# A change to a kernel

A Trainium2 kernel in raw Bass. Each change is traced through the code before it is run; then its result is given, and at the end why.

## The inputs

From the reference program:

~~~python
D_MODEL = 1024
BATCH = 1
SEQ = 512
DEPTH = 1
MIX_WIDTH = D_MODEL
NSA_WIDTH = MIX_WIDTH // 2
NSA_HEAD_DIM = 64
NSA_HEADS = NSA_WIDTH // NSA_HEAD_DIM
NSA_KV_HEADS = 2
NSA_GROUP = NSA_HEADS // NSA_KV_HEADS
NSA_KV_WIDTH = NSA_KV_HEADS * NSA_HEAD_DIM
CMP_STRIDE = 16
CMP_BLOCK = 2 * CMP_STRIDE
CMP_HIDDEN = 4 * NSA_HEAD_DIM
SEL_BLOCK = 64
N_SELECT = 16
WINDOW = 512
Q_BLOCK = 128
FORCED_SCORE = 1.0e4
MLSTM_WIDTH = MIX_WIDTH - NSA_WIDTH
MLSTM_HEADS = 4
MLSTM_V_DIM = MLSTM_WIDTH // MLSTM_HEADS
MLSTM_QK_DIM = MLSTM_V_DIM // 2
MLSTM_QK_WIDTH = MLSTM_HEADS * MLSTM_QK_DIM
MLSTM_CHUNK = 64
CONV_WIDTH = 4
REL_BUCKETS = 32
REL_MAX_DISTANCE = 128
MEM_TOKENS = 256
XATTN_HEADS = 4
XATTN_HEAD_DIM = D_MODEL // XATTN_HEADS
D_FF = -(-8 * D_MODEL // (3 * 256)) * 256
NORM_EPS = 1e-6
NEG_INF = -1.0e30
IN_WIDTH = sum(IN_SIZES)
IN_OFFSETS = tuple(int(o) for o in np.cumsum(IN_SIZES)[:-1])
DEPTH_2 = 2
N_A = DEPTH_2 // 2
N_B = DEPTH_2 - N_A
N_HEADS = 16
def setup_inputs(seed=0):
    out = dict(first_inputs(seed))
    for name, value in second_inputs(seed + 1).items():
        if name != "x":
            out[name + "_2"] = value
    return out
def setup_inputs(seed=0):
    import zlib
    import numpy as np
    out = dict(_drawn_inputs(seed))
    spreads = {}
    factors = {'cmp_pos_k': 8.0,
     'cmp_pos_v': 6.615,
     'conv_b': 5.522,
     'mlstm_norm': 3.57,
     'mix_norm_post': 3.404,
     'xattn_norm_pre': 4.263,
     'mem_norm': 2.747,
     'xattn_norm_post': 4.194,
     'ffn_norm_pre': 3.757,
     'ffn_norm_post': 5.925,
     'ffn1_norm_2': 8.0,
     'mix_norm_2': 8.0,
     'ffn2_norm_2': 8.0,
     'conv_b_pw1_2': 59.51,
     'conv_b_dw_2': 53.205,
     'conv_ln_g_2': 45.592,
     'conv_ln_b_2': 64.0,
     'conv_b_pw2_2': 61.584,
     'kv_norm_2': 26.468,
     'final_norm_2': 8.698}
    for name, (base, spread) in spreads.items():
        noise = np.random.default_rng([zlib.crc32(name.encode()), seed]).standard_normal(out[name].shape)
        drawn = base * np.exp(spread * noise) if base else spread * noise
        out[name] = __import__('jax').numpy.asarray(drawn.astype(out[name].dtype))
    for name, factor in factors.items():
        out[name] = (out[name] * factor).astype(out[name].dtype)
    return out
~~~

## The kernel

This version passes the check below. Parts that the changes do not touch are left out, as marked.

~~~python
import concourse.bass as bass
import numpy as np
from concourse import mybir
from contextlib import ExitStack
P = 128
D, S, MEM, DFF = 1024, 512, 256, 2816
HALF = 256
KC = D // P
FC = DFF // P
TB = S // P
DH = 64
NCMP = S // 16 - 1
GW = 2 * NCMP + 2
TAPS = 31
PAD = TAPS - 1
PIECES = [(c, 0, S) for c in range(KC - 1)] + [(KC - 1, h * S // 2, S // 2) for h in range(2)]
SHARES = [(7, 11, 13)] * (KC - 2) + [(10, 8, 13)] + [(13, 6, 12), (13, 8, 10)]
# ... lines 18 to 36 left out
ML_ROW = 2 * S + 2 * P
# ... lines 38 to 50 left out
UNIT = KC * P
RING = 4
# ... lines 53 to 55 left out
CONV_UNITS = {"gu0": 12, "gu1": 12, "dn1": KC, "gu2": 8, "dn2": KC, "gu3": 0, "dn3": KC, "gu4": 8}
PAIRS = [(n, (2 * FC - c) // 2 if n[0] == "g" else KC // 2) for n, c in CONV_UNITS.items()]
SLABS = ("dn1", "dn2", "dn3")
TAIL = {"dn1": "dt1", "dn2": "dt2", "dn3": "dt3"}
LEAD_CHUNKS, TAIL_AT = 8, 16
TAIL_CHUNKS = FC - TAIL_AT
# ... lines 62 to 66 left out
BLOCK = 4 * P
# ... lines 68 to 74 left out
STAGES = [("in", 32, 24), ("out", 8, 8), ("xkv", 16, 16), ("xq", 8, 8), ("xo", 8, 8),
          ("gu0", 44, 12), ("dn0", 24, 8), ("gu1", 44, 12), ("dn1", 16, 16), ("dt1", 8, 8), ("pw1", 16, 16),
          ("pw2", 8, 8), ("gu2", 44, 8), ("dn2", 16, 16), ("dt2", 8, 8), ("kv", 16, 16), ("gu3", 44, 0),
          ("dn3", 16, 16), ("dt3", 8, 8), ("q", 8, 8), ("o", 8, 8), ("gu4", 44, 8), ("dn4", 24, 8)]
OPERANDS = [("mix", 8), ("cmp", 2), ("nsa", 4), ("ml", 4), ("mem", 8), ("xq", 8), ("xo", 8),
            ("gu0", 16), ("gu1", 16), ("pw1", 8), ("pw2", 2 * len(LN_GROUPS)), ("gu2", 8), ("kv", 8),
            ("q", 8), ("o", 8), ("gu4", 8)]
WHOLE = {"post_x": 4, "post_ffn": 7}
NORMS = [("mix", 8, 7, 1), ("mem", 8, 9, 1), ("post_mix", 8, 9, 1), ("xq", 8, 0, 1), ("post_x", 12, 13, 2), ("gu0", 0, 0, 1),
         ("post_ffn", 9, 10, 2), ("gu1", 0, 0, 1), ("pw1", 8, 9, 1), ("ln_0", 0, 0, 2), ("ln_1", 0, 0, 2), ("gu2", 8, 9, 1),
         ("kv", 8, 9, 1), ("q", 8, 9, 1), ("gu4", 8, 9, 1), ("final", 9, 8, 2)]
# ... lines 86 to 88 left out
GU_BANKS = {"gu0": ((1, 2, 3, 4), (0, 5, 6, 7), (4, 5, 6, 7)), "gu1": ((0, 1, 2, 3), (4, 5, 6, 7), (4, 5, 6, 7)),
            "gu2": ((0, 1, 2, 3), (4, 5, 6, 7)), "gu4": ((0, 1, 2, 3), (4, 5, 6, 7))}
# ... lines 91 to 98 left out
def starts(sizes):
    found, at = {}, 0
    for name, size, *_ in sizes:
        found[name], at = at, at + size
    return found, at
U0, UNITS = starts(STAGES)
B0, _ = starts([(n, b) for n, _, b in STAGES])
UEND = {n: U0[n] + k for n, k, _ in STAGES}
BEND = {n: B0[n] + b for n, _, b in STAGES}
R0, _ = starts(OPERANDS)
SQ0, _ = starts([(n, sq) for n, sq, _, _ in NORMS])
# ... lines 110 to 115 stand in the diff
PARTED0, _ = starts([(f, LEAD_CHUNKS + TAIL_CHUNKS if f"dn{f}" in SLABS else FC) for f in range(5)])
SPLIT0, _ = starts([(n, NPAIRS[n] // 2 - 1 if n in NPAIRS else 0) for n, _, _ in STAGES])
NORM, _ = starts([(n, stats) for n, _, _, stats in NORMS])
# ... lines 119 to 128 left out
        self.eng, self.sem, self.base, self.n = eng, sem, 0, 0
# ... lines 130 to 142 left out
def block_program(nc, t, out):
    f32, f32r = mybir.dt.float32, mybir.dt.float32r
    ALU, ACT, AX = mybir.AluOpType, mybir.ActivationFunctionType, mybir.AxisListType
    mult, add, sub, amax, amin = ALU.mult, ALU.add, ALU.subtract, ALU.max, ALU.min
    ctx = ExitStack()
    with ctx:
        def held(stack):
            return lambda name, width, dt=f32: stack.enter_context(nc.sbuf_tensor(name, [P, width], dt))
        sb = held(ctx)
        def sem(name):
            return ctx.enter_context(nc.semaphore(name))
        def dram(name, shape):
            return nc.dram_tensor(name, shape, f32).ap()
        with ExitStack() as h:
            w_raw, s_raw = held(h)("w_raw", RING * UNIT), held(h)("s_raw", RING * UNIT)
# ... lines 158 to 181 left out
        with ExitStack() as ph:
# ... lines 183 to 186 left out
            qk, mo, gsb = p("qk", 4 * S), p("mo", 4 * S), p("gsb", S)
            gate, kc = p("gate", TB * 24), p("k_cmp", NCMP + 1)
            ml_col = p("ml_col", 2 * 4 * TB)
            cmp_h, cmp_w2, gbias = p("cmp_h", 4 * GW), p("cmp_w2", 4 * DH), p("gbias", 2)
            with ExitStack() as q:
# ... lines 192 to 199 left out
                onehot, r_bias = qk[:, 0:S + 8], mo[:, 0:HBM_BIAS]
# ... lines 201 to 204 left out
            with ExitStack() as q:
                p2 = held(q)
                decay, weight_sum = p2("decay", 4 * ML_ROW), p2("weight_sum", 4 * S)
# ... lines 208 to 232 left out
        stab_dram = dram("ml_stabilizer", (4, S))
# ... lines 234 to 251 left out
        conv_in, gates_in, gates_turned = (sem(n) for n in ("conv_in", "gates_in", "gates_turned"))
        gathered, hid_bias, hid_act, cmp_proj, cmp_out = (sem(n) for n in ("gathered", "hid_bias", "hid_act", "cmp_proj", "cmp_out"))
# ... lines 254 to 261 stand in the diff
        c_half, c_half_out = sem("c_half"), sem("c_half_out")
        c_glu, c_diag, c_pe, c_taps, c_product_made, c_product_used, c_conv, c_cent, c_norm, c_acc_made, c_sq, c_sums = (
            sem("c_" + n) for n in ("glu", "diag", "pe", "taps", "product_made", "product_used", "conv", "cent", "norm", "acc_made",
# ... lines 265 to 269 left out
        mix_r_made, mix_spread, xq_summed = sem("mix_r_made"), sem("mix_spread"), sem("xq_summed")
        s_v, s_vout, s_qk, s_kept, s_taken, s_scan, s_wt, s_turned, s_wT_made, s_pv, s_const = (
            sem("st_" + n) for n in ("v", "vout", "qk", "kept", "taken", "scan", "wt", "turned", "wT_made", "pv", "const"))
# ... lines 273 to 280 stand in the diff
            at = (s % 4) * 2 * S + half * S
            return n_p[:, at:at + n]
        def nsa_col(kind, s, half):
# ... lines 284 to 288 left out
        def stick_pair(tile, slot, n, row=S, at=0):
            return tile[:, slot * 2 * row:(slot + 1) * 2 * row].rearrange("p (h n) -> p h n", n=row)[:, :, at:at + n]
        def cut(tile, k, w=S):
            return tile[:, bass.ds(k * w, w)]
        def col(name, c=0):
            return vec[:, bass.ds(c + VEC[name], 1)]
# ... lines 295 to 298 left out
        ml_rows = [sq[0:4, 0:S], g_raw[0:4, 0:S], sq[0:4, S:2 * S], acc[0:4, :], t0[0:4, :], t1[0:4, :]]
        stab, stab_masked = ml_space[:, 12 * S:16 * S], ml_space[:, 4 * S:8 * S]
        def ml_decay(i, half):
            pair, kb = ML_ITEMS[i]
            at = (2 * pair + half) * ML_ROW + ML_AT[kb]
            return decay[:, at:at + S - kb * P]
        def ml_both(i):
            pair, kb = ML_ITEMS[i]
            both_rows = decay[:, 2 * pair * ML_ROW:(2 * pair + 2) * ML_ROW].rearrange("p (h n) -> p h n", n=ML_ROW)
# ... lines 308 to 355 left out
        def block_of(tile, s, b, n=1):
            at = 2 * s * UNIT + b * BLOCK
            return tile[:, at:at + n * BLOCK]
# ... lines 359 to 419 left out
        def _(sp):
            def load_x(i):
                sp.dma_start(cut(x, i, 2 * S), t["x"][:, 2 * i:2 * i + 2].rearrange("p c n -> p (c n)")).then_inc(x_in[i], 16)
            load_x(0)
            sp.dma_start(vec[:], t["vectors"]).then_inc(vec_in, 16)
            def load(slot, src, q):
                u = 4 * q + slot
                if not (isinstance(q, int) and u < RING):
                    sp.wait_ge(w_lo_made, u - 3)
                width = src.shape[-1]
                sp.dma_start(w_raw[:, slot * UNIT:slot * UNIT + width], src).then_inc(raw_in[slot], 16)
            def flat(w):
                return w.rearrange("u p k n -> u p (k n)")
            def stage(name, w):
                w = flat(w)
                q0 = U0[name] // RING
                for it in rounds(sp, w.shape[0] // RING):
                    for j in range(RING):
                        load(j, w[bass.ds(RING * it + j, 1)].rearrange("u p n -> (u p) n"), q0 + it)
            def stage_pairs(name, w):
                w = flat(w)
                n0 = CONV_UNITS[name]
                def block(u):
                    return w[bass.ds(u, 1)].rearrange("u p n -> (u p) n")
                for u in range(n0 + 4):
                    load(u % RING, block(u), (U0[name] + u) // RING)
                def load_pairs(it):
                    for s in range(2):
                        g, u = PAIR0[name] + 2 * it + s, n0 + 4 * it + 2 * s
                        gate, up = block(u), block(u + 1)
                        sp.wait_ge(w_lo_made, U0[name] + u - 2)
# ... lines 451 to 456 stand in the diff
                        sp.dma_start(block_of(w_raw, s, 2), up[:, 0:BLOCK]).then_inc(raw_in[2 * s + 1], 16)
                for it in range(1, NPAIRS[name] // 2):
                    load_pairs(it)
            def stage_down(name, w, pairs):
                w = flat(w)
                q0 = U0[name] // RING
                g_end = PAIR0[pairs] + NPAIRS[pairs]
                for it in rounds(sp, KC // 4, peel=1):
                    for j in range(12):
                        if isinstance(it, int) and it == 0 and j < RING:
                            sp.wait_ge(pair_used, 6 * (g_end - 2 + j // 2) + 4 + j % 2)
                        k0, kn = DN_KS[j % 3]
                        src = w[bass.ds(4 * it + j // 3, 1), :, k0 * P:(k0 + kn) * P].rearrange("u p n -> (u p) n")
                        load(j % RING, src, q0 + 3 * it + j // RING)
            def stage_slabs(name, w, pairs):
# ... lines 472 to 474 left out
                def behind(pairs, j):
                    sp.wait_ge(pair_used, 6 * (PAIR0[pairs] + NPAIRS[pairs] - 2 + j // 2) + 4 + j % 2)
# ... lines 477 to 480 left out
                for p in (2, 3):
                    s, g, u = p % 2, PAIR0[name] + p, KC + 2 * p
                    first, second = part(2 * p, 1), part(2 * p + 1, 1)
                    sp.wait_ge(w_lo_made, U0[name] + u - 2)
                    sp.dma_start(block_of(w_raw, s, 3), second[:, BLOCK:2 * BLOCK]).then_inc(raw_in[2 * s + 1], 16)
                    sp.wait_ge(pair_used, 6 * (g - 2) + 1)
                    sp.dma_start(block_of(w_raw, s, 0), first[:, 0:BLOCK]).then_inc(raw_in[2 * s], 16)
                    sp.wait_ge(pair_used, 6 * (g - 2) + 4)
                    sp.dma_start(block_of(w_raw, s, 1), first[:, BLOCK:2 * BLOCK]).then_inc(raw_in[2 * s], 16)
                    sp.wait_ge(pair_used, 6 * (g - 2) + 5)
                    sp.dma_start(block_of(w_raw, s, 2), second[:, 0:BLOCK]).then_inc(raw_in[2 * s + 1], 16)
# ... lines 492 to 496 left out
            for r, (kind, n) in enumerate(IN_ORDER):
# ... lines 498 to 504 left out
                if r == 2:
                    sp.dma_start(cst[:], t["consts"]).then_inc(cst_in, 16)
# ... lines 507 to 510 left out
            stage_pairs("gu0", t["w_gu0"])
            stage_down("dn0", t["w_dn0"], "gu0")
# ... lines 513 to 523 left out
            def fetch(p):
                sp.wait_ge(spilled[p % 2], 16 * (8 + p // 2 + 1))
                if p >= 2:
                    sp.wait_ge(s_qk, 4 * (p - 1))
                    sp.wait_ge(s_v, p - 1)
# ... lines 529 to 538 left out
        def _(pe):
# ... lines 540 to 599 left out
            def gu_row(name):
                pe.wait_ge(gu_diag, 1 + ("gu0", "gu1").index(name))
# ... lines 602 to 690 left out
            def strassen(name, f):
                n0, n = CONV_UNITS[name], NPAIRS[name]
                for it in range(n // 2):
                    for s in range(2):
# ... lines 695 to 724 left out
                        product(s, "S3", "T3", "Z", False, False).then_inc(pair_used, 1)
                        pe.wait_ge(pair_lo, 4 * g + 4)
                        moved("B22")
                        product(s, "S4", "B22", "Y", False, True).then_inc(pair_used, 1)
            def pairs_left(name, f):
                return lambda: last_product(name, f, NPAIRS[name] - 1, 1)
            def slab_last(name, p, s):
# ... lines 732 to 735 left out
                product(s, "A22", "T4", "Z", False, True, True).then_inc(w_used, 2)
            def slab_pairs(name):
                for p in range(NPAIRS[name]):
# ... lines 739 to 745 left out
                    product(s, "A11", "B11", "X", True, False, True).then_inc(pair_used, 1)
# ... lines 747 to 750 left out
                    product(s, "S1", "T1", "W", True, True, True).then_inc(pair_used, 1)
# ... lines 752 to 755 left out
                    product(s, "S2", "T2", "Y", False, False, True).then_inc(pair_used, 1)
                    moved("B21")
                    product(s, "A12", "B21", "X", False, True, True).then_inc(pair_used, 1)
# ... lines 759 to 761 left out
                    product(s, "S3", "T3", "Z", False, False, True).then_inc(pair_used, 1)
                    pe.wait_ge(pair_lo, 4 * g + 4)
                    moved("B22")
                    product(s, "S4", "B22", "Y", False, True, True).then_inc(pair_used, 1)
# ... lines 766 to 826 left out
            def in_values(idx):
# ... lines 828 to 834 left out
                if idx == 4:
                    pe.wait_ge(m_colout, 1)
# ... lines 837 to 877 left out
                    nc.tensor.matmul(bank[2 * (s % 2) + half][:, 0:nsa_n(s)], qT[rs, c * S + qb * P:c * S + (qb + 1) * P],
                                     (kS, kW)[br - 1][rs, 0:nsa_n(s)], start=True, stop=True).then_inc(n_qk, 1)
            w2 = lambda w, f: cmp_w2[:, (2 * w + f) * DH:(2 * w + f + 1) * DH]
# ... lines 881 to 887 stand in the diff
                                                skip_group_check=True)
                last.then_inc(cmp_proj, 1)
            def cmp_values():
# ... lines 891 to 903 left out
            def gate_columns():
                pe.wait_ge(m_row, 1)
                for r, row in enumerate((ml_rows[0], ml_rows[3])):
                    for k in range(TB):
                        at = 3 * P + 4 * (TB * r + k)
                        last = nc.tensor.transpose(bank[7][:, at:at + 4], row[:, k * P:(k + 1) * P], ident[0:4, 0:4])
                last.then_inc(m_col, 1)
# ... lines 911 to 929 left out
            pe.wait_ge(pad_done, 1)
# ... lines 931 to 995 left out
            def nsa_values(s):
# ... lines 997 to 999 left out
                if s == 0:
                    pe.wait_ge(m_colout, 1)
# ... lines 1002 to 1017 left out
            def ml_scores(i):
                pair, kb = ML_ITEMS[i]
                if i >= 2:
                    pe.wait_ge(m_weight, i - 1)
# ... lines 1022 to 1029 left out
                last.then_inc(m_qk, 1)
            def ml_values(i):
                pair, kb = ML_ITEMS[i]
                pe.wait_ge(m_weight, i + 1)
# ... lines 1034 to 1042 left out
                last.then_inc(m_pv, 1)
# ... lines 1044 to 1244 left out
            def ln_sums(i):
                m = LN_ORDER[i]
                _, at, n = PIECES[m]
# ... lines 1248 to 1444 left out
        def _(act):
# ... lines 1446 to 1646 left out
            def post_tile(norm, src, dst, gain, c, half=None):
# ... lines 1648 to 1650 left out
                nc.scalar.activation(dst[:, c * S + at:c * S + at + n], src[:, 0:n], ACT.Copy,
                                     scale=col(gain, c)).then_inc(yb_late if half else evacuated, 1)
# ... lines 1653 to 1656 left out
            def operand_pair(post, base, gain, half, p):
                act.wait_ge(posted, base + 4 * half + p + 1)
                for c in (2 * p, 2 * p + 1):
                    nc.scalar.activation(half_of(h_hi, c, half), half_of(x, c, half), ACT.Copy, scale=col(gain, c)).then_inc(op_hi, 1)
# ... lines 1661 to 1664 left out
            def mix_high(c):
                act.wait_ge(x_in[c // 2], 16)
                nc.scalar.activation(cut(h_hi, c), cut(x, c), ACT.Copy, scale=col("mix_norm_pre", c)).then_inc(op_hi, 1)
# ... lines 1668 to 1671 left out
            act.wait_ge(bias_fill, 1)
# ... lines 1673 to 1701 left out
            for r, (kind, n) in enumerate(IN_ORDER):
# ... lines 1703 to 1712 left out
                if kind == "block" and 14 <= n < 18:
                    act.wait_ge(conv_in, n - 13)
                    nc.scalar.activation(cut(qk, n - 14), cut(qk, n - 14), ACT.Silu, bias=col("conv_b", n - 14)).then_inc(acted_mix, 1)
# ... lines 1716 to 1720 left out
                if (kind, n) == ("block", 20):
                    act.wait_ge(k_add, 4)
                    nc.scalar.activation(cmp_p, cmp_p, ACT.Exp).then_inc(k_exp, 1)
                    act.wait_ge(m_abs, 2)
                    steps.done(nc.scalar.activation(ml_rows[4], ml_rows[4], ACT.Exp, scale=-1.0))
                    nc.scalar.activation(ml_rows[4], ml_rows[4], ACT.Ln, bias=const("one", 4)).then_inc(m_soft, 1)
# ... lines 1727 to 1731 left out
                    nc.scalar.activation(pT_cmp[:], banks[1][:, S:3 * S], ACT.Copy).then_inc(n_pT, 1)
                    hidden(1)
            def ml_decays(i):
# ... lines 1735 to 1741 stand in the diff
                    dst, a = ml_decay(i, half), ml_col[:, 4 * kb + hd:4 * kb + hd + 1]
                    at = hd * S + kb * P
                    last = nc.scalar.activation(dst[:, 0:P], stab_masked[:, at:at + P], ACT.Exp, bias=a)
                    if kb < 3:
                        last = nc.scalar.activation(dst[:, P:S - kb * P], stab[:, at + P:(hd + 1) * S], ACT.Exp, bias=a)
                last.then_inc(m_decay, 1)
# ... lines 1748 to 1782 left out
            nc.scalar.activation(floor_2[:], ml_col[:, 4 * TB:8 * TB], ACT.Exp, scale=2.0).then_inc(m_floor, 1)
            for pair in range(2):
                act.wait_ge(m_pv, 4 * pair + 4)
# ... lines 1786 to 1801 left out
            for u in range(16):
# ... lines 1803 to 1806 left out
                if u - 1 in MIX_POSTS:
# ... lines 1808 to 1814 left out
                    nc.scalar.activation(cut(h_hi, c), cut(x, c), ACT.Copy, scale=col("xattn_norm_pre", c)).then_inc(op_hi, 1)
# ... lines 1816 to 1858 left out
            def second_half(name, post, base, gain):
# ... lines 1860 to 1864 left out
                act.wait_ge(gu_r_made, 1 + ("gu0", "gu1").index(name))
# ... lines 1866 to 1870 left out
                act.wait_ge(gu_spread, 1 + ("gu0", "gu1").index(name))
# ... lines 1872 to 1899 left out
            def products(m, i0, i1):
                c, _, width = PIECES[m]
# ... lines 1902 to 2075 left out
            for half in range(2):
# ... lines 2077 to 2080 left out
                for p in range(4):
                    act.wait_ge(last_out, KC * half + 2 * p + 2)
                    act.dma_start(pair_of(out, p, half), pair_of(x, p, half)).then_inc(out_done, 16)
            act.wait_ge(out_done, 16 * KC)
        @block.vector
        def _(dve):
# ... lines 2087 to 2095 left out
            def lo_part(operand, c, gain, src=x, hi=h_hi, lo=h_lo, n=S):
# ... lines 2097 to 2100 left out
                else:
                    V.scalar_tensor_tensor(cut(lo, c, n), cut(src, c, n), col(gain, c), hi_c, mult, sub).then_inc(op_lo, 1)
# ... lines 2103 to 2126 left out
                        dve.wait_ge(w_used, U0[name] + per * it + j + 1)
                        result(it, j)
            def raw(s, name_w, n=1):
# ... lines 2130 to 2135 stand in the diff
                    if name_w == "S1":
                        for slot in (2 * s, 2 * s + 1):
# ... lines 2138 to 2149 stand in the diff
                        V.tensor_tensor(raw(s, "S4"), raw(s, "A12"), raw(s, "S2"), add).then_inc(pair_sum, 1)
            def low_a(name, p, s):
                dve.wait_ge(pair_sum, 4 * (PAIR0[name] + p) + 4)
                dve.wait_ge(pair_hi, 3 * (PAIR0[name] + p) + 1)
                V.tensor_tensor(block_of(w_below, s, 0, 2), raw(s, "A11", 2), block_of(w_hi, s, 0, 2).bitcast(f32), sub).then_inc(pair_lo, 1)
            def low_s12(name, p, s):
                dve.wait_ge(pair_hi, 3 * (PAIR0[name] + p) + 2)
                V.tensor_tensor(block_of(w_lo, s, 0, 2), raw(s, "S1", 2), extra_of(s, 0, 2).bitcast(f32), sub).then_inc(pair_lo, 1)
            def low_a22(name, p, s):
                if p >= 2:
                    dve.wait_ge(w_used, U0[name] + CONV_UNITS[name] + 2 * p - 2)
                dve.wait_ge(pair_hi, 3 * (PAIR0[name] + p) + 3)
                V.tensor_tensor(pair_low(s, "A22"), raw(s, "A22"), pair_high(s, "A22").bitcast(f32), sub).then_inc(w_lo_made, 2)
            def low_s3(name, p, s):
                V.tensor_tensor(pair_low(s, "S3"), raw(s, "A21"), pair_high(s, "S3").bitcast(f32), sub).then_inc(pair_lo, 1)
            def low_s4(name, p, s):
                dve.wait_ge(w_hi_made, U0[name] + CONV_UNITS[name] + 2 * p + 2)
                V.tensor_tensor(pair_low(s, "S4"), raw(s, "S4"), pair_high(s, "S4").bitcast(f32), sub).then_inc(pair_lo, 1)
            def top(name, p, s):
                dve.wait_ge(pair_used, 6 * (PAIR0[name] + p) + 6)
                dve.wait_ge(seeded, 3 * (PAIR0[name] + p) + 2)
                V.tensor_tensor(pair_bank(s, "Y"), pair_bank(s, "Y"), cut(sq, s, HALF), add).then_inc(top_made, 1)
                V.tensor_tensor(pair_bank(s, "W"), pair_bank(s, "Z"), cut(sq, s, HALF), add).then_inc(top_made, 1)
            def gate_up(name, f, norm, gain, down, posted_first=False):
                n0, n = CONV_UNITS[name], NPAIRS[name]
# ... lines 2175 to 2187 left out
                def normed(*cs):
                    for c in cs:
# ... lines 2190 to 2192 left out
                        V.scalar_tensor_tensor(to, both(cut(x, c)), col(gain, c), both(rB[:]), mult, mult).then_inc(t_raw, 1)
# ... lines 2194 to 2215 left out
                def a_part(*cs):
                    for c in cs:
# ... lines 2218 to 2220 left out
                        elif c >= LOW_CHUNKS:
                            dve.wait_ge(pair_used, 6 * (PAIR0[name] + n))
# ... lines 2223 to 2293 left out
            def slabs(name, f, operand, gain):
                tail, n = TAIL[name], NPAIRS[name]
                def lead_out(c):
                    dve.wait_ge(w_used, U0[name] + c + 1)
                    V.scalar_tensor_tensor(cut(x, c), bank[c][:], 0.5, cut(x, c), mult, add).then_inc(evacuated, 1)
# ... lines 2299 to 2366 left out
                for c in range(KC):
# ... lines 2368 to 2371 left out
                    V.scalar_tensor_tensor(cut(x, c), bank[c % 4][:], 0.5, cut(x, c), mult, add).then_inc(evacuated, 1)
                    lo_part(operand, c, gain)
            def down(name, operand, gain, by=0.5):
                def result(it, j):
                    if j % 3 == 2:
                        c = 4 * it + j // 3
                        V.scalar_tensor_tensor(cut(x, c), bank[j // 3][:], by, cut(x, c), mult, add).then_inc(evacuated, 1)
# ... lines 2379 to 2383 left out
            def post_chunk(c, yb, gain):
                dst = (t0, t1)[c % 2]
                steps.done(V.scalar_tensor_tensor(dst[:], cut(yb, c), col(gain, c), rB[:], mult, mult))
                V.tensor_tensor(cut(x, c), cut(x, c), dst[:], add).then_inc(posted, 1)
# ... lines 2388 to 2390 left out
            def post_pair(norm, yb, made, half, p):
# ... lines 2392 to 2397 left out
                V.tensor_tensor(pair_of(x, p, half), pair_of(x, p, half), dst, add).then_inc(posted, 1)
# ... lines 2399 to 2403 left out
            def add_squares(norm, half, p):
# ... lines 2405 to 2408 left out
                else:
                    dve.wait_ge(x_summed, i)
                    V.tensor_tensor(cut(sq_x, half), cut(sq_x, half), cut(sq, 1), add).then_inc(x_summed, 1)
            def post_halves(norm, yb, made, name, gain, splits):
# ... lines 2413 to 2437 left out
                dve.wait_ge(gu_r_copied, 1 + ("gu0", "gu1").index(name))
# ... lines 2439 to 2444 left out
            def mix_add(c):
# ... lines 2446 to 2448 left out
                V.tensor_tensor(acc[:], cut(sq, 0) if c == 1 else acc[:], cut(sq, c % 2), add).then_inc(summed, 1)
            V.memset(r_bias[:, 0:P], NEG).then_inc(bias_fill, 1)
            V.memset(u_pad[:], 0.0).then_inc(pad_done, 1)
            V.memset(g_raw[:], 0.0).then_inc(pad_done, 1)
# ... lines 2453 to 2470 left out
            def gates_by_token():
                dve.wait_ge(gates_turned, 1)
                V.tensor_copy(gate[:], bank[7][:, 2 * P:2 * P + TB * 24]).then_inc(gates_part, 1)
                dve.wait_ge(gates_part, 1)
                g0 = gate[:, 0:24].rearrange("p (h r) -> p h r", r=3)[:, :, 0]
                V.tensor_scalar(g0, g0, const("has_block"), None, mult)
            def hidden_bias(w):
                dve.wait_ge(hid_turned, w + 1)
# ... lines 2479 to 2485 stand in the diff
                steps.done(V.tensor_scalar(row(0), row(0), bi, None, add))
                steps.done(V.tensor_scalar(row(1), row(1), bf, None, add))
                V.scalar_tensor_tensor(row(4), row(1), -1.0, row(1), mult, amax).then_inc(m_abs, 1)
                V.memset(row(5), 0.0).then_inc(m_abs, 1)
            def gate_rows_2():
                dve.wait_ge(m_soft, 1)
                dve.wait_ge(m_abs, 2)
                steps.done(V.scalar_tensor_tensor(row(1), row(1), 0.0, row(4), amin, sub))
                steps.done(V.tensor_tensor_scan(row(2), row(1), row(5), 0.0, add, amin))
                steps.done(V.tensor_copy(row(1), row(2)))
                steps.done(V.tensor_tensor(row(0), row(0), row(1), sub))
                steps.done(V.tensor_tensor_scan(row(2), row(0), row(0), 0.0, amax, amax))
                steps.done(V.scalar_tensor_tensor(row(3), row(1), -1.0, row(2), mult, sub))
                V.tensor_scalar(row(2), row(2), -1.0, None, mult).then_inc(m_row, 1)
# ... lines 2500 to 2503 left out
            def cmp_values_in():
                V.tensor_reduce(of_group[:], ident.rearrange("p (c j) -> p c j", j=32), AX.X, add).then_inc(k_group, 1)
# ... lines 2506 to 2519 left out
            def cmp_add():
# ... lines 2521 to 2523 left out
                for half in range(2):
# ... lines 2525 to 2527 left out
                    for qb in range(TB):
                        n = 8 * qb + 7
                        last = V.tensor_tensor(dst[:, qb, :, 0:n], scores[:, qb, :, 0:n], bias[:, :, 0:97 + P * qb:16][:, :, ::-1], add)
# ... lines 2531 to 2535 left out
            def cmp_scale():
                dve.wait_ge(k_exp, 1)
                steps.done(V.tensor_reduce(total, blocks, AX.X, add))
# ... lines 2539 to 2550 left out
            def nsa_add(s):
                c, qb, br = NSA_ITEMS[s]
                n = nsa_n(s)
                for half in range(2):
# ... lines 2555 to 2558 left out
                    V.tensor_tensor_reduce(nsa_p(s, half, n), bank[2 * (s % 2) + half][:, 0:n], toep[:, h * S:h * S + n][:, ::-1], -1.0, 3.0e38,
                                           add, amin, nsa_col(0, s, half)).then_inc(n_add, 1)
# ... lines 2561 to 2572 left out
            dve.wait_ge(pad_done, 2)
            V.tensor_tensor(cmp_fold[:], const("ident", P, 0, GW), const("ident", P, GW, P), add).then_inc(fold_made, 1)
            i = 0
            for r, (kind, n) in enumerate(IN_ORDER):
# ... lines 2577 to 2594 left out
                elif n < 6:
# ... lines 2596 to 2601 left out
                    for par in range(2):
                        for head in range(2):
                            s4 = t0[head * DH:(head + 1) * DH, :].rearrange("p (ch m e) -> p e m ch", e=2, m=8)[:, par]
                            for late in range(2):
                                V.tensor_copy(g[par * DH:(par + 1) * DH, 8 * late:8 * late + 8, head * NCMP:(head + 1) * NCMP],
                                              s4[:, :, late:late + NCMP]).then_inc(gather_part, 1)
                    V.tensor_copy(g[:, :, 2 * NCMP:2 * NCMP + 1],
                                  vec[:, VEC["pos_k"] + 16 * w:VEC["pos_k"] + 16 * w + 16].unsqueeze(2)).then_inc(gather_part, 1)
                    dve.wait_ge(gather_part, 9 * (w + 1))
# ... lines 2611 to 2817 left out
            def taps(m, n0, n1):
                c = PIECES[m][0]
                p, q, _ = SHARES[m]
# ... lines 2821 to 2851 left out
            for it in range(KC // 2):
                for j in range(4):
# ... lines 2854 to 2882 left out
                    if j % 2:
                        c = 2 * it + j // 2
                        dve.wait_ge(acted, ACTED0["pw1"] + c + 1)
                        V.scalar_tensor_tensor(conv_tap(c, PAD), t1[:], col("b_pw1", c), t0[:], add, mult).then_inc(c_glu, 1)
# ... lines 2887 to 2954 left out
            def result(name, operand, gain, bias, ready=0, places=None):
                def after(it, j):
                    c = 4 * it + j
                    b = places[it][j] if places else j
                    V.scalar_tensor_tensor(cut(x, c), bank[b][:], 0.0 if bias is None else col(bias, c), cut(x, c), add, add).then_inc(evacuated, 1)
# ... lines 2960 to 2974 left out
            gate_up("gu3", 3, None, "ffn1_1", "dn3")
# ... lines 2976 to 3013 left out
            result("o", "gu4", "ffn2_1", None, 4, O_BANKS)
            gate_up("gu4", 4, "gu4", "ffn2_1", "dn4")
            down("dn4", "final", None)
            split("dn4", 1, 12, 11)
            for half in range(2):
# ... lines 3019 to 3022 left out
                V.scalar_tensor_tensor(half_of(x, KC - 1, half), bank[3 + half][:, 0:HALF], 0.5, half_of(x, KC - 1, half), mult,
                                       add).then_inc(evacuated, 1)
                half_factor("final", half)
                dve.wait_ge(half_spread, 5 + half)
                for c in range(KC):
                    V.scalar_tensor_tensor(half_of(x, c, half), half_of(x, c, half), col("final_norm", c), bank[(7, 0)[half]][:, 0:HALF],
                                           mult, mult).then_inc(last_out, 1)
        @block.gpsimd
# ... lines 3031 to 3038 stand in the diff
                    pool.wait_ge(stat_done, NORM[name])
                G.memset(acc[:, 0:n], 0.0).then_inc(summed, 1)
                for c in range(chunks):
                    pool.wait_ge(squared, SQ0[name] + c + 1)
                    pool.wait_ge(summed, base + c + 1)
                    G.tensor_tensor(acc[:, 0:n], acc[:, 0:n], sq[:, (c % 2) * S:(c % 2) * S + n], add).then_inc(summed, 1)
            def sum_post(name):
# ... lines 3046 to 3048 left out
                for half in (None, 0, 1):
                    for c in range(WHOLE[name]) if half is None else range(WHOLE[name], KC):
                        cols = slice(0, S) if half is None else tokens(half)
                        pool.wait_ge(squared, SQ0[name] + i + 1)
# ... lines 3053 to 3058 stand in the diff
            pool.wait_ge(bias_out, 16)
# ... lines 3060 to 3070 stand in the diff
            pool.wait_ge(m_pv, 8)
            pool.dma_start(mem[:], t["mem"].rearrange("p c n -> p (c n)")).then_inc(mem_in, 16)
# ... lines 3073 to 3079 stand in the diff
                for i in range(1, SHARES[m][1]):
                    n = PRODUCT0[m] + i
                    if i > 1:
# ... lines 3083 to 3086 left out
                    G.tensor_tensor(acc_m, cut(c_product, (n - 1) % 4)[:, 0:width] if i == 1 else acc_m, cut(c_product, n % 4)[:, 0:width],
                                    add).then_inc(c_product_used, 2 if i == 1 else 1)
# ... lines 3089 to 3091 left out
                    G.tensor_tensor(acc_m, acc_m, ln_s[:, at:at + width], sub).then_inc(c_acc_made, 1)
                if m == 3:
                    for first in range(2):
# ... lines 3095 to 3103 stand in the diff
    "mem_norm": "mem_norm", "xattn_norm_post": "xattn_norm_post", "ffn_norm_pre": "ffn_norm_pre",
    "ffn_norm_post": "ffn_norm_post", "kv_norm": "kv_norm_2", "final_norm": "final_norm_2", "b_dw": "conv_b_dw_2",
    "ln_g": "conv_ln_g_2", "ln_b": "conv_ln_b_2", "b_pw2": "conv_b_pw2_2", "conv_b": "conv_b", "mlstm_norm": "mlstm_norm",
# ... lines 3107 to 3122 left out
def constants():
# ... lines 3124 to 3135 left out
    return np.ascontiguousarray(np.concatenate([made[n] for n, _ in CONSTS], axis=1), dtype=np.float32)
# ... lines 3137 to 3189 left out
~~~

## The check

Each version is built for the chip and then run in the instruction-level simulator with its race detector on. The run must end, and the outputs must be finite and agree with the reference within bounds. A version can fail by a data race, a semaphore race, a deadlock, NaN or inf, wrong values, a read of memory that it has not written, or a refusal by the build. The simulator fills memory that was never written with NaN and refuses most reads of bytes that still belong to an earlier tile.

## Change 1, to the kernel above

~~~diff
--- before.py
+++ after.py
@@ -110,6 +110,7 @@
 ACTED0, _ = starts([("gu0", FC), ("gu1", FC), ("pw1", KC + 1), ("gu2", FC), ("gu3", FC), ("gu4", FC)])
 SUM0, _ = starts([(n, sums) for n, _, sums, _ in NORMS])
 PAIR0, _ = starts(PAIRS)
+S1_0, _ = starts([(n, k - 2 if n[0] == "g" else 0) for n, k in PAIRS])
 NPAIRS = dict(PAIRS)
 T_RAW0, _ = starts([(n, 12 if n[0] == "g" else 4) for n, _ in PAIRS])
 T_PART0, _ = starts([(n, 7) for n, _ in PAIRS])
@@ -254,8 +255,8 @@
         n_qk, n_add, n_exp, n_scaled, n_turned, n_pT, n_pv = (sem("nsa_" + n) for n in ("qk", "add", "exp", "scaled", "turned", "pT", "pv"))
         k_qk, k_clear, k_add, k_exp, k_group = (sem("cmp_" + n) for n in ("qk", "clear", "add", "exp", "group"))
         hid_turned, hid_rows, fold_made = sem("hid_turned"), sem("hid_rows"), sem("cmp_fold_made")
-        m_row, m_col, m_colout, m_stab_out, m_stab_in, m_masked, m_floor, m_qk, m_decay, m_weight, m_added, m_pv = (
-            sem("ml_" + n) for n in ("row", "col", "colout", "stab_out", "stab_in", "masked", "floor", "qk", "decay", "weight", "added", "pv"))
+        m_row, m_col, m_colout, m_stab_moved, s1_base, m_masked, m_floor, m_qk, m_decay, m_weight, m_added, m_pv = (
+            sem("ml_" + n) for n in ("row", "col", "colout", "stab_moved", "s1_base", "masked", "floor", "qk", "decay", "weight", "added", "pv"))
         m_h, m_sq, m_ms, m_var, m_root = (sem("ml_" + n) for n in ("h", "sq", "ms", "var", "root"))
         m_soft, m_inv, m_factor = sem("ml_soft"), sem("ml_inv"), sem("ml_factor")
         x_qk, x_max, x_exp, x_scaled, x_turned, x_pT, x_pv = (sem("x_" + n) for n in ("qk", "max", "exp", "scaled", "turned", "pT", "pv"))
@@ -273,8 +274,8 @@
         pair_hi, pair_lo, pair_sum, pair_used = (sem("pair_" + n) for n in ("hi", "lo", "sum", "used"))
         seeded, top_made = sem("pair_seeded"), sem("pair_top_made")
         t_raw, t_hi, t_lo = sem("t_raw"), sem("t_hi"), sem("t_lo")
-        last_out, out_done, w2_in = sem("last_out"), sem("out_done"), sem("w2_in")
-        gb_in, bias_fill, pad_done, gather_part, gates_part, m_abs = (sem(n) for n in ("gb_in", "bias_fill", "pad_done", "gather_part", "gates_part", "ml_abs"))
+        last_out, out_done, cmp_in = sem("last_out"), sem("out_done"), sem("cmp_in")
+        s1_in, bias_fill, pad_done, gather_part, gates_part, m_abs = (sem(n) for n in ("s1_in", "bias_fill", "pad_done", "gather_part", "gates_part", "ml_abs"))
         def nsa_n(s):
             return P * (NSA_ITEMS[s][1] + 1)
         def nsa_p(s, half, n):
@@ -451,6 +452,10 @@
                         sp.dma_start(block_of(w_raw, s, 3), up[:, BLOCK:2 * BLOCK]).then_inc(raw_in[2 * s + 1], 16)
                         sp.wait_ge(pair_used, 6 * (g - 2) + 1)
                         sp.dma_start(block_of(w_raw, s, 0), gate[:, 0:BLOCK]).then_inc(raw_in[2 * s], 16)
+                        sp.wait_ge(pair_used, 6 * (g - 2) + 2)
+                        if S1_0[name] + 2 * it + s > 2:
+                            sp.wait_ge(s1_in, 16 * (S1_0[name] + 2 * it + s - 2))
+                        sp.dma_start(block_of(s_raw, s, 0), up[:, 0:BLOCK]).then_inc(s1_base, 16)
                         sp.wait_ge(pair_used, 6 * (g - 2) + 4)
                         sp.dma_start(block_of(w_raw, s, 1), gate[:, BLOCK:2 * BLOCK]).then_inc(raw_in[2 * s], 16)
                         sp.wait_ge(pair_used, 6 * (g - 2) + 5)
@@ -881,7 +886,7 @@
             def cmp_keys():
                 hid = lambda f, h: cmp_h[:, f * GW + h * NCMP:f * GW + (h + 1) * NCMP]
                 pe.wait_ge(hid_act, 2)
-                pe.wait_ge(w2_in, 16)
+                pe.wait_ge(cmp_in, 32)
                 for h in range(2):
                     for f in range(2):
                         last = nc.tensor.matmul(bank[7][h * DH:(h + 1) * DH, 0:NCMP], w2(0, f), hid(f, h), start=f == 0, stop=f == 1,
@@ -1735,7 +1740,7 @@
                 pair, kb = ML_ITEMS[i]
                 if i == 0:
                     act.wait_ge(m_colout, 1)
-                    act.wait_ge(m_stab_in, 16)
+                    act.wait_ge(m_stab_moved, 32)
                     act.wait_ge(m_masked, 4 * TB)
                 for half in range(2):
                     hd = 2 * pair + half
@@ -2130,6 +2135,8 @@
                 if name_w in ("S1", "S2", "S4"):
                     return block_of(s_raw, s, ("S1", "S2", "S4").index(name_w), n)
                 return block_of(w_raw, s, ("A11", "A12", "A21", "A22").index(name_w), n)
+            def by_dma(name, p):
+                return name[0] == "g" and p >= 2
             def sums(name, p, s, turn, *names):
                 g = PAIR0[name] + p
                 for name_w in names:
@@ -2138,12 +2145,16 @@
                             dve.wait_ge(raw_in[slot], 16 * ((U0[name] + CONV_UNITS[name]) // RING + SPLIT0[name] + 2 * turn + 1))
                         if p == 0:
                             dve.wait_ge(w_used, U0[name] + CONV_UNITS[name] - 2)
-                        V.tensor_tensor(raw(s, "S1"), raw(s, "A21"), raw(s, "A22"), add).then_inc(pair_sum, 1)
+                        if by_dma(name, p):
+                            dve.wait_ge(s1_in, 16 * (S1_0[name] + p - 1))
+                        else:
+                            V.tensor_tensor(raw(s, "S1"), raw(s, "A21"), raw(s, "A22"), add).then_inc(pair_sum, 1)
                     elif name_w == "S3":
-                        dve.wait_ge(pair_sum, 4 * g + 1)
-                        V.tensor_tensor(raw(s, "A21"), raw(s, "A11"), raw(s, "A21"), add).then_inc(pair_sum, 1)
+                        if not by_dma(name, p):
+                            dve.wait_ge(pair_sum, 4 * g + 1)
+                        V.tensor_tensor(raw(s, "A21"), raw(s, "A11"), raw(s, "A21"), add).then_inc(pair_sum, 2 if by_dma(name, p) else 1)
                     elif name_w == "S2":
-                        dve.wait_ge(pair_sum, 4 * g + 1)
+                        dve.wait_ge(pair_sum, 4 * g + (2 if by_dma(name, p) else 1))
                         V.tensor_tensor(raw(s, "S2"), raw(s, "S1"), raw(s, "A11"), add).then_inc(pair_sum, 1)
                     else:
                         dve.wait_ge(pair_sum, 4 * g + 3)
@@ -2479,7 +2490,7 @@
                 V.tensor_copy(cmp_h[:, 2 * w * GW:(2 * w + 2) * GW], bank[4][:, 2 * w * GW:(2 * w + 2) * GW]).then_inc(hid_bias, 2)
             row = lambda k: ml_rows[k]
             def gate_rows_1():
-                dve.wait_ge(gb_in, 16)
+                dve.wait_ge(cmp_in, 32)
                 bi, bf = gbias[0:4, 0:1], gbias[0:4, 1:2]
                 steps.done(V.tensor_copy(row(0), gsb[MI:MI + 4, :]))
                 steps.done(V.tensor_copy(row(1), gsb[MF:MF + 4, :]))
@@ -3031,8 +3042,8 @@
         def _(pool):
             G = nc.gpsimd
             pool.dma_start(onehot[0:32, 0:S + 8], t["onehot_rel"]).then_inc(rel_in, 16)
-            pool.dma_start(cmp_w2[:], t["cmp_w2"]).then_inc(w2_in, 16)
-            pool.dma_start(gbias[0:4, :], t["gate_bias"]).then_inc(gb_in, 16)
+            pool.dma_start(cmp_w2[:], t["cmp_w2"]).then_inc(cmp_in, 16)
+            pool.dma_start(gbias[0:4, :], t["gate_bias"]).then_inc(cmp_in, 16)
             def sum_chunks(name, n=S, chunks=KC):
                 base = SUM0[name]
                 if NORM[name]:
@@ -3053,6 +3064,12 @@
                         pool.wait_ge(summed, SUM0[name] + i + 1)
                         G.tensor_tensor(acc[:, cols], acc[:, cols], sq[:, 0:cols.stop - cols.start], add).then_inc(summed, 1)
                         i += 1
+            def first_sums(name, w):
+                w = w.rearrange("u p k n -> u p (k n)")
+                for p in range(2, NPAIRS[name]):
+                    up = w[CONV_UNITS[name] + 2 * p + 1]
+                    pool.wait_ge(s1_base, 16 * (S1_0[name] + p - 1))
+                    pool.dma_start(block_of(s_raw, p % 2, 0), up[:, BLOCK:2 * BLOCK], accum_op=add).then_inc(s1_in, 16)
             pool.wait_ge(bias_sb, 1)
             pool.wait_ge(bias_fill, 1)
             pool.dma_start(bias_dram, r_bias[0:8, :]).then_inc(bias_out, 16)
@@ -3060,11 +3077,11 @@
             pool.dma_start(toep[:].rearrange("p (h n) -> p h n", n=S),
                            bass.AP(tensor=bias_dram.tensor, offset=1, ap=[[1, P], [HBM_BIAS, 8], [1, S]])).then_inc(toep_in, 16)
             pool.wait_ge(m_row, 1)
-            pool.dma_start(stab_dram, ml_rows[2]).then_inc(m_stab_out, 16)
-            pool.wait_ge(m_stab_out, 16)
+            pool.dma_start(stab_dram, ml_rows[2]).then_inc(m_stab_moved, 16)
+            pool.wait_ge(m_stab_moved, 16)
             pool.wait_ge(w_used, UEND["in"])
-            pool.dma_start(stab, bass.AP(tensor=stab_dram.tensor, offset=0, ap=[[0, P], [1, 4 * S]])).then_inc(m_stab_in, 16)
-            pool.wait_ge(m_stab_in, 16)
+            pool.dma_start(stab, bass.AP(tensor=stab_dram.tensor, offset=0, ap=[[0, P], [1, 4 * S]])).then_inc(m_stab_moved, 16)
+            pool.wait_ge(m_stab_moved, 32)
             for k in range(4 * TB):
                 pool.wait_ge(n_add, 2 * (8 + k))
                 G.tensor_tensor(stab_masked[:, k * P:(k + 1) * P], stab[:, k * P:(k + 1) * P], const("not_after"), add).then_inc(m_masked, 1)
@@ -3073,7 +3090,9 @@
             sum_chunks("mem", MEM)
             sum_chunks("post_mix")
             sum_post("post_x")
+            first_sums("gu0", t["w_gu0"])
             sum_post("post_ffn")
+            first_sums("gu1", t["w_gu1"])
             sum_chunks("pw1")
             for m, (_, at, width) in enumerate(PIECES):
                 acc_m = cut(c_acc, m % 2)[:, 0:width]
@@ -3095,9 +3114,12 @@
                         pool.wait_ge(ln_first, 1)
                         G.tensor_tensor(cut(cv, first), cut(cv, first), ln_s[:], sub).then_inc(c_cent, 1)
             sum_chunks("gu2")
+            first_sums("gu2", t["w_gu2"])
             sum_chunks("kv")
+            first_sums("gu3", t["w_gu3"])
             sum_chunks("q")
             sum_chunks("gu4")
+            first_sums("gu4", t["w_gu4"])
             sum_chunks("final", chunks=KC - 1)
 _VECTORS = {
     "mix_norm_pre": "mix_norm_pre", "mix_norm_post": "mix_norm_post", "xattn_norm_pre": "xattn_norm_pre",
~~~

### Trace

1. The hunks in order.
- `S1_0` counts `k - 2` pairs per gate/up stage.
- The semaphores `m_stab_out`, `m_stab_in`, `w2_in` and `gb_in` give way to `m_stab_moved`, `s1_base`, `cmp_in` and `s1_in`. The count stays the same.
- `load_pairs` on SP gains a DMA of `up[:, 0:BLOCK]` into `s_raw` block 0 of slot s, with two waits.
- `cmp_keys` waits `cmp_in` 32. The first `ml_decays` waits `m_stab_moved` 32.
- `sums` on DVE: for `by_dma` pairs S1 becomes a wait, S3 adds 2 to `pair_sum`, and S2 waits 4g + 2.
- `gate_rows_1` waits `cmp_in` 32. The two Pool loads increment `cmp_in`.
- `first_sums` is new on Pool: an accumulating DMA into `s_raw`, called five times.
- The stabilizer DMAs share `m_stab_moved`.

2. Counts. PAIRS gives (44-12)/2 = 16 for gu0 and gu1, 18 for gu2 and gu4, 22 for gu3, and 4 for each dn. `S1_0` is therefore gu0 0, gu1 14, gu2 28, gu3 44, gu4 64, with 80 sums in all. The dn entries add 0. Pool calls `first_sums` in the order gu0, gu1, gu2, gu3, gu4, which matches.

3. Does the merged `cmp_in` let a reader pass too early? Both DMAs may be in flight together and share the count. Each reader waits 32, the full total, so partial counts of 16 + 16 cannot meet it. Both tiles have then landed.

4. `m_stab_moved`: Pool waits 16 before issuing the second DMA, and only the first can supply that. Pool and ACT then wait 32. The 16-wait completes before the second DMA is issued, so no mixed increment can meet it. Waits in unprinted lines are not shown; the printed users of the old names are all replaced.

5. Data of S1. The old form was `raw(s, "A21") + raw(s, "A22")`. Printed SP lines load A22 (block 3) from `up[:, BLOCK:2 * BLOCK]` and A21 (block 2) from `up[:, 0:BLOCK]`. The new base is `up[:, 0:BLOCK]` and the addend is `up[:, BLOCK:2 * BLOCK]`, so the sum is the same. On SP `up = block(u + 1)` with u = n0 + 4it + 2s, hence unit n0 + 2p + 1 for p = 2it + s. Pool takes `w[CONV_UNITS[name] + 2 * p + 1]`. For gu0 p = 2 both give unit 17; for p = 15 both give 43, the last of 44. The destination slot p % 2 equals s. Block 0 of slot 1 starts at 2048 elements and ends at 2560, inside 4096.

6. Order of base and accumulate. For gu0 p = 2, SP has 0 + 2 > 2 false, so no `s1_in` wait; base 1 brings `s1_base` to 16. Pool waits 16*(0+2-1) = 16, accumulates, and `s1_in` becomes 16. At p = 3 SP waits `s1_in` 16 and then issues base 2; Pool waits 32. At p = 15 SP waits 16*13 and Pool waits 16*14. For gu1 p = 2 SP waits 16*14, the last gu0 sum, and Pool waits 16*15. The Trainium skill's DMA page warns that an accumulate beside another access of the same bytes loses writes, and that two in-flight DMAs on one semaphore mix their counts. Here base and accumulate alternate strictly, with one in flight on each semaphore, so neither hazard arises.

7. Is the accumulate legal? The DMA page ties accumulation to GpSimd's queue, and `pool.dma_start(..., accum_op=add)` uses it. The destination names each element once. Rows are 512 fp32 values, below the 2048-element CCE limit. The source is DRAM and the destination SBUF. `s_raw` is fp32; the declaration of the weights is unprinted, but they already load plainly by SP into fp32 `w_raw`, and HWDGE cannot cast.

8. Does the base overwrite S1 of pair g - 2 while it is still being read? Its readers are DVE's S2 sum, `low_s12`, and the high-part conversion. SP waits `pair_used` 6(g-2) + 2. In `slab_pairs` the increments go A11 (1), S1 (2), S2 (3), A12 (4), S3 (5), S4 (6). The gate form prints its end in the same order, and its start is left out. `low_s12` reads S1 and S2 in a single instruction and writes the low part that the S1 product consumes. It waits `pair_hi` 3g + 2, so the conversion precedes it. The S2 sum precedes `low_a`, which waits `pair_sum` 4g + 4. S4 reads S2, not S1. The second product's increment therefore lies behind every S1 reader.

9. Does DVE see a finished S1? It waits `16 * (S1_0[name] + p - 1)`: 16 for gu0 p = 2, 224 for p = 15, exactly the sum of that pair. The `raw_in` waits stay in front, still covering A11 and A21 for S3. Other engines reach S1 through later `pair_sum` values, all raised after this wait in DVE's order.

10. `pair_sum` arithmetic. Before, in the order S1, S3, S2, S4, the values were 4g+1, +2, +3, +4. Now S3 raises 4g to 4g+2, S2 makes 4g+3, S4 makes 4g+4. S2 waits 4g+2, which S3 supplies; S4 waits 4g+3, which S2 supplies. If S2 were issued before S3, the 4g+2 wait would hang DVE. The call sites are left out. The unchanged S4 wait of 4g+3 is for its operand S2, which makes S2 the third increment; with S2 second it would name S3 instead. The printed numbering therefore supports S3 first. That suspicion rests on an unseen line and cannot carry a fault.

11. S3 loses its wait of 4g+1. That wait covered the old S1 instruction, which read A21 before S3 overwrote it. No instruction reads A21 for S1 now, because the DMA takes it from DRAM. For p = 0 and 1, and for all dn pairs, `by_dma` is false and the old instruction and wait remain.

12. Handover between stages. Pair 0 of the next stage writes S1 by DVE, which already waited the final `s1_in`, so the last DMAs are ordered before it. Base p = 2 in a stage waits for pair 0's second product, which covers any older use of that slot.

13. Can the queues block each other? SP for pair p needs accumulate p - 1, whose base it has already issued. Pool must only have arrived at `first_sums`. For gu0 it first finishes `sum_post("post_x")`, for gu1 `sum_post("post_ffn")`: sums of the norms feeding those stages, whose input weights come earlier on SP. For gu2 and gu4 its own norm sum comes first. For gu3 the kv sum comes first, and kv is loaded before gu3. SP needs Pool only from p = 3 and DVE from p = 2, behind convolutional units and two pairs. In the other direction, `first_sums("gu0")` delays `sum_post("post_ffn")`, which needs dn0, later than every gu0 pair; likewise gu1 before pw1, gu2 before kv, gu3 before q, and gu4 before final. No printed cycle appears. The placement of squares on ACT in gu2 and gu4 is left out.

14. Weighing. The riskiest new access is the accumulating DMA over `s_raw` block 0. It is closed on one side by `pool.wait_ge(s1_base, ...)` and on the other by the `s1_in` waits of DVE and SP, with `pair_used` 6(g-2)+2 guarding the old readers. The remaining doubt is the hidden order of S3 and S2 and the hidden ACT waits. The forecast is a pass.

Verdict before the run: it passes the check (chance of passing: 84 in 100).

### Result

The version passed the check. It also gave the right result on a Trainium2 chip.

## Why change 1 passed

A near version failed with a semaphore race:

~~~text
SemaphoreRace: SP (I-361) increments semaphore 174:ml_s1_base from 16 to 32 and is not ordered after Pool (I-36216)'s wait for it >= 16, which can be met by SP (I-351) (incremented it to 16) and also by this update: on hardware the wait may pass after either.
~~~

From that version to this one:

~~~diff
--- before.py
+++ after.py
@@ -454,4 +454,6 @@
                         sp.dma_start(block_of(w_raw, s, 0), gate[:, 0:BLOCK]).then_inc(raw_in[2 * s], 16)
                         sp.wait_ge(pair_used, 6 * (g - 2) + 2)
+                        if S1_0[name] + 2 * it + s > 2:
+                            sp.wait_ge(s1_in, 16 * (S1_0[name] + 2 * it + s - 2))
                         sp.dma_start(block_of(s_raw, s, 0), up[:, 0:BLOCK]).then_inc(s1_base, 16)
                         sp.wait_ge(pair_used, 6 * (g - 2) + 4)
~~~

The easiest place to break is the handover of `s1_base` and `s1_in` between SP and Pool. Each base DMA adds 16 to `s1_base`, and `first_sums` waits `16 * (S1_0[name] + p - 1)`. For gu0 pair 2 that is 16, for pair 3 it is 32.

The near version lacks only `sp.wait_ge(s1_in, 16 * (S1_0[name] + 2 * it + s - 2))` and its `if`. Its message says SP (I-361) raises `ml_s1_base` from 16 to 32 without being ordered after the wait for 16 of Pool (I-36216). By the counts, that is gu0 pair 3's base against pair 2's wait. `pair_used` there names an earlier pair and orders nothing with Pool.

In this version SP at pair 3 first waits `s1_in` 16. Only Pool's accumulate of pair 2 supplies it, issued after Pool's wait has passed. The same holds across stages: gu1 pair 2 makes SP wait 224, gu0's fourteenth sum.

The rule that decides comes from the message: an increment that could meet a wait which did not count it must be ordered after that wait, or after the increments that the wait counted. The near version had neither. The Trainium skill's DMA page gives the chip's reason: engines finish independently, so two DMAs in flight on one semaphore can mix into 16. The page's warning on accumulates is met too: each waits for its base to land.

The trace in hindsight. The forecast was right. Step 6 decided it, with the strict alternation of base and accumulate; its 16, 32, 16*13, 16*14 and 16*15 recount correctly. Step 13 is false where it says "SP needs Pool only from p = 3". That holds for gu0 alone; in gu1 the guard is 14 + 2 > 2, so SP waits 224 at p = 2, as step 6 itself says. The same sentence's "behind convolutional units" fails for gu3, whose `CONV_UNITS` entry is 0.

Step 6 also leaves out DVE's wait on `s1_in` against Pool's next increment. The printed lines order that increment after those the wait counted, since Pool waits for a base that SP issues only after its own wait on `s1_in`. Steps 8, 10 and 13 rest partly on left-out lines: the start of the gate products, the order of S3 and S2, and ACT's waits. The pass settles these for the simulator, and the chip run gave the right result.

To carry over. When one queue's DMA feeds another queue's wait on a running count, check that the producer's next increment waits for something the consumer issues after its own wait, or for the increments which that wait counted, including at the first pair of each later stage.
